# Reordering the weight sums of the paired gate tiles, freeing the raw weight buffer on a different semaphore, and loading the residual input in two parts

A Trainium2 kernel in raw Bass, reviewed for correctness before it was run.

## The reference

~~~python
import jax, jax.numpy as jnp
from jax import lax
import numpy as np
D_MODEL = 1024
BATCH = 1
SEQ = 512
DEPTH = 1
DEC_BATCH = 8
DEC_SEQ = 1
PAST_LEN = 4096
PAGE_SIZE = 128
N_HEADS_A = 4
DK_A = 128
DV_A = 256
MLSTM_CHUNK = 128
D_B = 1024
N_GROUPS_B = 4
DG_B = D_B // N_GROUPS_B
CHUNK_B = 128
D_FF = 2816
CONV_W = 3
EPS = 1e-6
P_IN = 2 * N_HEADS_A * DK_A + 2 * N_HEADS_A * DV_A + 2 * N_HEADS_A + 2 * D_B + 2 * D_MODEL
kernel_name = "hybrid_mlstm_gmlp_convffn_step"
def rmsnorm(x, g):
    xf = x.astype(jnp.float32)
    r = lax.rsqrt(jnp.mean(xf * xf, axis=-1, keepdims=True) + EPS)
    return (xf * r * g.astype(jnp.float32)).astype(x.dtype)
def split_in(z):
    sizes = (N_HEADS_A * DK_A, N_HEADS_A * DK_A, N_HEADS_A * DV_A, N_HEADS_A * DV_A,
             N_HEADS_A, N_HEADS_A, D_B, D_B, D_MODEL, D_MODEL)
    idx = np.cumsum(sizes)[:-1].tolist()
    return jnp.split(z, idx, axis=-1)
def mlstm_chunk(carry, q, k, v, ig, lf):
    C, n, m = carry
    L = q.shape[-2]
    causal = jnp.tril(jnp.ones((L, L), dtype=bool))
    b = jnp.cumsum(lf, axis=-1)
    logD = b[..., :, None] - b[..., None, :] + ig[..., None, :]
    logD = jnp.where(causal, logD, -jnp.inf)
    inter = b + m[..., None]
    m_t = jnp.maximum(inter, jnp.max(logD, axis=-1))
    Dmat = jnp.exp(logD - m_t[..., None])
    w_inter = jnp.exp(inter - m_t)
    s = jnp.einsum('nhtk,nhsk->nhts', q, k) * Dmat
    num = jnp.einsum('nhts,nhsv->nhtv', s, v) + w_inter[..., None] * jnp.einsum('nhvk,nhtk->nhtv', C, q)
    den = jnp.sum(s, axis=-1) + w_inter * jnp.einsum('nhk,nhtk->nht', n, q)
    h = num / jnp.maximum(jnp.abs(den), jnp.exp(-m_t))[..., None]
    m_new = m_t[..., -1]
    w_last = Dmat[..., -1, :]
    decay = w_inter[..., -1]
    C_new = decay[..., None, None] * C + jnp.einsum('nhs,nhsv,nhsk->nhvk', w_last, v, k)
    n_new = decay[..., None] * n + jnp.einsum('nhs,nhsk->nhk', w_last, k)
    return (C_new, n_new, m_new), h
def mlstm_branch(q, k, v, ig, lf, C, n, m):
    N, S = q.shape[0], q.shape[1]
    L = min(S, MLSTM_CHUNK)
    nc = S // L
    def to_chunks(t):
        t = t.astype(jnp.float32).reshape((N, nc, L) + t.shape[2:])
        t = jnp.moveaxis(t, 1, 0)
        return jnp.swapaxes(t, 2, 3)
    xs = (to_chunks(q), to_chunks(k), to_chunks(v), to_chunks(ig), to_chunks(lf))
    def step(carry, xc):
        return mlstm_chunk(carry, *xc)
    init = (C.astype(jnp.float32), n.astype(jnp.float32), m.astype(jnp.float32))
    (C, n, m), h = lax.scan(step, init, xs)
    h = jnp.swapaxes(jnp.moveaxis(h, 0, 1), 2, 3).reshape(N, S, N_HEADS_A * DV_A)
    return h, C, n, m
def spatial_gate(u, vn, w_s, b_s):
    N, S, _ = vn.shape
    L = min(S, CHUNK_B)
    nc = S // L
    vg = vn.reshape(N, nc, L, N_GROUPS_B, DG_B)
    causal = jnp.tril(jnp.ones((L, L), dtype=bool))
    w = jnp.where(causal, w_s[:, :L, :L], 0.0).astype(vn.dtype)
    mixed = jnp.einsum('gts,ncsgd->nctgd', w, vg) + b_s[:, :L].T[None, None, :, :, None].astype(vn.dtype)
    return u * mixed.reshape(N, S, D_B)
def layer(x, C, n, m, conv_buf, w_in, b_ig, b_fg, g1, g_v, w_s, b_s, w_a, w_b, w_o, g2, w_up, c_w, c_b, w_down):
    N, S, _ = x.shape
    xn = rmsnorm(x, g1)
    z = xn @ w_in
    q, k, v, o, ig, fg, u, vb, ga, gb = split_in(z)
    q = q.reshape(N, S, N_HEADS_A, DK_A)
    k = k.reshape(N, S, N_HEADS_A, DK_A) * (DK_A ** -0.5)
    v = v.reshape(N, S, N_HEADS_A, DV_A)
    ig = ig.astype(jnp.float32) + b_ig.astype(jnp.float32)
    lf = jax.nn.log_sigmoid(fg.astype(jnp.float32) + b_fg.astype(jnp.float32))
    h, C, n, m = mlstm_branch(q, k, v, ig, lf, C, n, m)
    y_a = (jax.nn.sigmoid(o) * h.astype(x.dtype)) @ w_a
    u = jax.nn.gelu(u)
    vn = rmsnorm(jax.nn.gelu(vb), g_v)
    y_b = spatial_gate(u, vn, w_s, b_s) @ w_b
    x = x + (jax.nn.sigmoid(ga) * y_a + jax.nn.sigmoid(gb) * y_b) @ w_o
    xn = rmsnorm(x, g2)
    up = xn @ w_up
    pad = jnp.concatenate([conv_buf.astype(up.dtype), up], axis=1)
    conv = c_b + c_w[0] * pad[:, 0:S]
    for j in range(1, CONV_W):
        conv = conv + c_w[j] * pad[:, j:j + S]
    a, gval = jnp.split(conv, 2, axis=-1)
    x = x + (jax.nn.silu(a) * gval) @ w_down
    return x, C, n, m, pad[:, -(CONV_W - 1):], vn
def setup_inputs(seed: int = 0) -> dict:
    key = jax.random.key(seed)
    ks = jax.random.split(key, 24)
    nrm = jax.random.normal
    f32 = jnp.float32
    inp = {}
    inp['x_prompt'] = nrm(ks[0], (BATCH, SEQ, D_MODEL), f32)
    inp['x_sample'] = nrm(ks[1], (DEC_BATCH, DEC_SEQ, D_MODEL), f32)
    inp['state_mlstm_C'] = 0.5 * nrm(ks[2], (DEPTH, DEC_BATCH, N_HEADS_A, DV_A, DK_A), f32)
    inp['state_mlstm_n'] = 0.5 * nrm(ks[3], (DEPTH, DEC_BATCH, N_HEADS_A, DK_A), f32)
    inp['state_mlstm_m'] = nrm(ks[4], (DEPTH, DEC_BATCH, N_HEADS_A), f32)
    inp['state_ffn_conv'] = nrm(ks[5], (DEPTH, DEC_BATCH, CONV_W - 1, 2 * D_FF), f32)
    inp['w_in'] = nrm(ks[6], (DEPTH, D_MODEL, P_IN), f32) * D_MODEL ** -0.5
    inp['b_igate'] = -1.0 + 0.1 * nrm(ks[7], (DEPTH, N_HEADS_A), f32)
    inp['b_fgate'] = 3.0 + 0.1 * nrm(ks[8], (DEPTH, N_HEADS_A), f32)
    inp['g_norm1'] = 1.0 + 0.05 * nrm(ks[9], (DEPTH, D_MODEL), f32)
    inp['g_vnorm'] = 1.0 + 0.05 * nrm(ks[10], (DEPTH, D_B), f32)
    inp['w_spatial'] = 0.5 * nrm(ks[11], (DEPTH, N_GROUPS_B, CHUNK_B, CHUNK_B), f32) * CHUNK_B ** -0.5
    inp['b_spatial'] = 1.0 + 0.1 * nrm(ks[12], (DEPTH, N_GROUPS_B, CHUNK_B), f32)
    inp['w_branch_a'] = nrm(ks[13], (DEPTH, N_HEADS_A * DV_A, D_MODEL), f32) * (N_HEADS_A * DV_A) ** -0.5
    inp['w_branch_b'] = nrm(ks[14], (DEPTH, D_B, D_MODEL), f32) * D_B ** -0.5
    inp['w_out'] = nrm(ks[15], (DEPTH, D_MODEL, D_MODEL), f32) * D_MODEL ** -0.5
    inp['g_norm2'] = 1.0 + 0.05 * nrm(ks[16], (DEPTH, D_MODEL), f32)
    inp['w_up'] = nrm(ks[17], (DEPTH, D_MODEL, 2 * D_FF), f32) * D_MODEL ** -0.5
    inp['conv_w'] = nrm(ks[18], (DEPTH, CONV_W, 2 * D_FF), f32) * CONV_W ** -0.5
    inp['conv_b'] = 0.02 * nrm(ks[19], (DEPTH, 2 * D_FF), f32)
    inp['w_down'] = nrm(ks[20], (DEPTH, D_FF, D_MODEL), f32) * D_FF ** -0.5
    inp['g_final'] = 1.0 + 0.05 * nrm(ks[21], (D_MODEL,), f32)
    return inp
def reference(x_prompt, x_sample, state_mlstm_C, state_mlstm_n, state_mlstm_m, state_ffn_conv,
              w_in, b_igate, b_fgate, g_norm1, g_vnorm, w_spatial, b_spatial, w_branch_a, w_branch_b,
              w_out, g_norm2, w_up, conv_w, conv_b, w_down, g_final):
    nb = x_prompt.shape[0]
    xp, xs = x_prompt, x_sample
    Cp_l, np_l, mp_l, cp_l = [], [], [], []
    Cs_l, ns_l, ms_l, cs_l, vs_l = [], [], [], [], []
    for l in range(DEPTH):
        params = (w_in[l], b_igate[l], b_fgate[l], g_norm1[l], g_vnorm[l], w_spatial[l], b_spatial[l],
                  w_branch_a[l], w_branch_b[l], w_out[l], g_norm2[l], w_up[l], conv_w[l], conv_b[l], w_down[l])
        C0 = jnp.zeros((nb, N_HEADS_A, DV_A, DK_A), jnp.float32)
        n0 = jnp.zeros((nb, N_HEADS_A, DK_A), jnp.float32)
        m0 = jnp.zeros((nb, N_HEADS_A), jnp.float32)
        cb0 = jnp.zeros((nb, CONV_W - 1, 2 * D_FF), xp.dtype)
        xp, Cp, npr, mp, cp, _ = layer(xp, C0, n0, m0, cb0, *params)
        xs, Cs, ns, ms, cs, vs = layer(xs, state_mlstm_C[l], state_mlstm_n[l], state_mlstm_m[l],
                                       state_ffn_conv[l], *params)
        Cp_l.append(Cp); np_l.append(npr); mp_l.append(mp); cp_l.append(cp)
        Cs_l.append(Cs); ns_l.append(ns); ms_l.append(ms); cs_l.append(cs); vs_l.append(vs)
    y_prompt = rmsnorm(xp, g_final)
    y_sample = rmsnorm(xs, g_final)
    return (y_prompt, y_sample,
            jnp.stack(Cp_l), jnp.stack(np_l), jnp.stack(mp_l), jnp.stack(cp_l),
            jnp.stack(Cs_l), jnp.stack(ns_l), jnp.stack(ms_l), jnp.stack(cs_l), jnp.stack(vs_l))
_drawn_inputs = setup_inputs
def setup_inputs(seed=0):
    import zlib
    import numpy as np
    out = dict(_drawn_inputs(seed))
    spreads = {}
    factors = {'conv_b': 4.364}
    for name, (base, spread) in spreads.items():
        noise = np.random.default_rng([zlib.crc32(name.encode()), seed]).standard_normal(out[name].shape)
        drawn = base * np.exp(spread * noise) if base else spread * noise
        out[name] = __import__('jax').numpy.asarray(drawn.astype(out[name].dtype))
    for name, factor in factors.items():
        out[name] = (out[name] * factor).astype(out[name].dtype)
    return out
~~~

## The kernel before

This version passed the check below.

Parts that the change does not touch are left out, as marked.

~~~python
from contextlib import ExitStack
import concourse.bass as bass
from concourse import mybir
F32 = mybir.dt.float32
F32R = mybir.dt.float32r
ALU = mybir.AluOpType
ACT = mybir.ActivationFunctionType
AX_X = mybir.AxisListType.X
P = 128
D_MODEL, SEQ, NB = 1024, 512, 8
NH, DK, DV = 4, 128, 256
NG, D_FF, CONV_W = 4, 2816, 3
EPS = 1e-6
TOK = SEQ + NB
HALF = TOK // 2
KT = D_MODEL // P
NC = SEQ // P
FT = D_FF // P
DVA = DV + 1
BIG = -3.0e38
S_FIRST = 0
S_GATE = 2
S_VB = 1
S_Q = S_VB + 8
S_U = S_Q + NH
S_K = S_U + 8
S_V = S_K + NH
S_O = S_V + 8
S_BY = S_O + 8
S_AY = S_BY + 16
S_WO = S_AY + 16
S_UP = S_WO + 8
S_DN = S_UP + 2 * FT
DN_CUTS = (0, 8, 15, 22)
N_SLOTS = S_DN + 3 * KT
PARTS = (slice(0, 280), slice(280, TOK))
Y_DVE = (5, 6)
CH = 120
XN_AT = ((), (), (), (), (0, 1), (2, 3), (4, 5), (6, 7))
WARM = 10
GW = 64
W_CUTS = (0, 2, 4, 8)
PLAIN = 4
HW = KT * P // 2
B_VB, B_SP, B_K, B_V, B_UNIT = 0, 8, 16, 20, 28
ROWB = 2 * NH * DK
ROW = ROWB + 4 * NH
# ... lines 48 to 56 left out
def hybrid_layer(nc, ins, outs):
    with ExitStack() as ctx:
        base = nc.sbuf_base + 64 - nc.sbuf_base % 64
        ARENA = 190528
        fence = ctx.enter_context(nc.sbuf_tensor("arena", [P, (ARENA + 64) // 4], F32))
# ... lines 62 to 64 left out
        def sb(name, shape, dt=F32):
            return ctx.enter_context(nc.sbuf_tensor(name, shape, dt))
        def sem(name):
            return ctx.enter_context(nc.semaphore(name))
        XB = KT * TOK * 4
# ... lines 70 to 107 left out
        LAST = (DN_CUTS[3] - DN_CUTS[2]) * P
# ... lines 109 to 132 left out
        assert Q0 + 41152 <= 165952
        xres = at("xres", [P, KT, TOK], Q0)
        th = at("th", [P, 4, KT // 2, HALF], Q0, F32R)
        tl = at("tl", [P, 4, KT // 2, HALF], Q0 + XB, F32R)
# ... lines 137 to 208 left out
        out_ps = [ctx.enter_context(nc.psum_tensor(f"out{t}", [P, 2, 512], F32)) for t in range(2)]
        trp = [ctx.enter_context(nc.psum_tensor(f"trp{t}", [P, NC, P], F32)) for t in range(2)]
        aux = ctx.enter_context(nc.psum_tensor("aux", [P, 2, 512], F32))
# ... lines 212 to 214 left out
        class Pair:
# ... lines 216 to 225 left out
            def place(self, w, f):
                return w[self.t0 if f % 4 < 2 else self.t1][:, (f % 2) * HW:(f % 2 + 1) * HW]
        pairs_w = [Pair(q) for q in range((KT - PLAIN) // 2)]
        def vb_slot(j):
            return At(S_FIRST + j if j < 2 else S_VB + j)
        def piece(q):
            return slice(W_CUTS[q] * P, W_CUTS[q + 1] * P)
        scratch = nc.dram_tensor("scratch", (NB, ROW), F32).ap()
        maxima = nc.dram_tensor("maxima", (NH, SEQ), F32).ap()
# ... lines 235 to 261 left out
        w_lo = sem("w_lo")
        done = sem("slots_done")
        evac = [sem(f"bank_emptied{t}") for t in range(2)]
        tr_done = sem("transposed")
# ... lines 266 to 310 left out
        s_m = sem("merged_lo")
        s_xres = sem("residual_loaded")
        s_bt = sem("x_combinations")
        s_th = sem("x_combinations_hi")
        s_tl = sem("x_combinations_lo")
        s_sw = sem("weight_sums")
        s_ch = sem("factor_hi")
        s_pl = sem("factor_lo")
        s_pd = sem("products_done")
        s_pc = sem("product_copied")
# ... lines 321 to 364 left out
        def _(sp):
            def load(n, src, width=KT * P):
                p = n.c % 2
                if n.c >= 2:
                    sp.wait_ge(w_lo, n(-1))
                sp.dma_start(raw[p][:, 0:width], src).then_inc(w_loaded[p], 16)
            def load_slots(first, last):
                with sp.Fori(0, (last - first) // 2) as i:
                    for t in range(2):
                        n = At(first + t, i, 2)
                        load(n, wp[n()])
                if (last - first) % 2:
                    load(At(last - 1), wp[last - 1])
            wp = ins["w_slots"]
            def first_load(q):
                sp.dma_start(raw_pair[:, :, piece(q)], wp[1:3, :, piece(q)].rearrange("t p c -> p t c")).then_inc(s_fw[q], 16)
            def load_x(k):
                sp.dma_start(x0[:, k, :], ins["x_all"][:, k, :]).then_inc(s_x[k], 16)
            sp.dma_start(gains[:, :, :], ins["gains"]).then_inc(s_g, 16)
            first_load(0)
            first_load(1)
            load_x(3)
            load_x(4)
            for t in range(2):
                sp.dma_start(raw[t][:, piece(2)], wp[1 + t][:, piece(2)]).then_inc(w_loaded[t], 16)
            for k in range(5, KT):
                load_x(k)
            sp.dma_start(gb[:, :], ins["gate_b"]).then_inc(s_const, 16)
            load(At(S_GATE), wp[0])
            load_slots(3, S_K)
            sp.wait_ge(s_xn, KT)
            for b in range(4):
                sp.dma_start(c_ring[:, b, :, :], ins["C_state"][b]).then_inc(s_cl[b], 16)
                load(At(S_K + b), wp[S_K + b])
            load_slots(S_V, S_O)
            sp.wait_ge(s_scr, 16)
            sp.dma_start(sc[:, :, :], scratch[:, ROWB:ROW].unsqueeze(0).broadcast_to([P, NB, 4 * NH])).then_inc(s_scal, 16)
            def load_row(b):
                sp.dma_start(rows[b % 4][:, :], scratch[b:b + 1, 0:ROWB].broadcast_to([P, ROWB])).then_inc(s_bc[b % 4], 16)
            for b in range(3):
                load_row(b)
                load(At(S_O + b), wp[S_O + b])
            sp.wait_ge(tr_done, B_UNIT)
            load_row(3)
            load(At(S_O + 3), wp[S_O + 3])
            for b in range(NB):
                t = b % 4
                sp.wait_ge(s_cn, b + 2)
                sp.dma_start(outs["C_sample"][b], c_ring[:, t, :, :]).then_inc(s_cs[t], 16)
                load(At(S_O + 4 + b), wp[S_O + 4 + b])
                if b + 4 < NB:
                    load_row(b + 4)
                    sp.wait_ge(s_cs[t], 16)
                    sp.dma_start(c_ring[:, t, :, :], ins["C_state"][b + 4]).then_inc(s_cl[t], 16)
            load_slots(S_O + 4 + NB, S_AY + 2 * PLAIN)
            for pr in pairs_w:
                n0, n1, n2, n3 = pr.n
                load(n0, wp[n0.c])
                load(n1, wp[n0.c + 2])
                sp.wait_ge(s_pl, 7 * pr.q + 2)
                sp.dma_start(raw[pr.t0][:, :], wp[n0.c + 1]).then_inc(w_loaded[pr.t0], 16)
                sp.wait_ge(s_pl, 7 * pr.q + 7)
                sp.dma_start(raw[pr.t1][:, :], wp[n0.c + 3]).then_inc(w_loaded[pr.t1], 16)
            load_slots(S_WO, S_DN)
            with sp.Fori(0, KT // 2) as i:
                for s in range(6):
                    a, b = DN_CUTS[s % 3], DN_CUTS[s % 3 + 1]
                    load(At(S_DN + s, i, 6), ins["w_dn"][i * 2 + s // 3, :, a * P:b * P], (b - a) * P)
            def store_y(a, j0, j1):
                sp.dma_start(outs["y"][:, j0:j1, PARTS[a]], y[:, j0:j1, PARTS[a]]).then_inc(s_yout, 16)
            sp.wait_ge(s_y, Y_DVE[0])
            store_y(0, 0, Y_DVE[0])
            sp.wait_ge(s_yp, KT - Y_DVE[0])
            store_y(0, Y_DVE[0], KT)
            for j0, j1 in ((0, 1), (1, 3), (3, 5), (5, Y_DVE[1])):
                sp.wait_ge(s_y, Y_DVE[0] + j1)
                store_y(1, j0, j1)
            sp.wait_ge(s_yout, 16 * 8)
        @block.scalar
        def _(act):
            def A(out, in_, func=ACT.Copy, **kw_):
                return act.activation(out, in_, func, **kw_)
            def split(n, width=KT * P):
                p = n.c % 2
                act.wait_ge(w_loaded[p], n.half(1) * 16)
                if n.c >= 2:
                    act.wait_ge(done, n())
                A(whi[p][:, 0:width], raw[p][:, 0:width]).then_inc(w_hi, 1)
            def ready(n):
                act.wait_ge(done, n(2))
            def apart():
                act.wait_ge(done, 1)
            def both(t):
                return t.rearrange("p (a b) -> p a b", a=2)
            def out2(n):
# ... lines 460 to 464 left out
            for k in range(3):
                act.dma_start(x0[:, k, :], ins["x_all"][:, k, :]).then_inc(s_x[k], 16)
            act.wait_ge(s_init, 1)
            table_of_sqrt()
# ... lines 469 to 481 left out
            for k in range(KT):
                if k == 4:
                    act.wait_ge(w_loaded[0], 32)
                    act.wait_ge(done, At(S_GATE)())
                    A(gate_cols(whi[0]), gate_cols(raw[0])).then_inc(w_hi, 1)
                    A(both(ftmp[0][:, :]), out2(At(S_FIRST))).then_inc(evac[0], 1)
# ... lines 488 to 552 left out
            for t in range(2):
                u_step(0, t, True)
            with act.Fori(1, 4) as i:
                for t in range(2):
                    u_step(i, t)
# ... lines 558 to 608 left out
            A(srt[:, 4:7, :], srt[:, 4:7, :], ACT.Exp).then_inc(s_sge, 1)
            with act.Fori(1, 4) as i:
                for t in range(2):
                    v_step(i, t)
            v_side(3, 1)
            def o_step(i, t):
# ... lines 615 to 625 left out
                A(both(so[:, b, :]), out2(n), ACT.Sigmoid).then_inc(evac[n.c % 2], 1)
            with act.Fori(0, 2) as i:
                for t in range(4):
                    o_step(i, t)
            act.wait_ge(s_p, 1)
            A(hah[:, :, SEQ:TOK], so[:, :, SEQ:TOK]).then_inc(s_hah, 1)
            with act.Fori(0, NC) as c:
                for t in range(4):
                    n = At(S_BY + t, c, 4)
# ... lines 635 to 655 left out
            def first_factors_hi(pr):
                act.wait_ge(w_loaded[pr.t0], pr.n[0].half(1) * 16)
                act.wait_ge(done, pr.n[0]())
                factor_hi(pr, 0)
                factor_hi(pr, 1)
            def next_factors_hi(pr):
                act.wait_ge(done, pr.n[1]())
                act.wait_ge(s_sw, 4 * pr.q + 4)
                factor_hi(pr, 2)
                factor_hi(pr, 3)
            def ay_plain(i):
                n = At(S_AY + 2 * i)
                last = i == PLAIN - 1
                if last:
                    first_factors_hi(pairs_w[0])
                else:
                    split(n.plus(2))
# ... lines 673 to 677 left out
                if last:
                    next_factors_hi(pairs_w[0])
                else:
                    split(n.plus(3))
# ... lines 682 to 685 left out
            def ay_pair(pr):
# ... lines 687 to 706 left out
                A(ftmp[1][:, :], ftmp[1][:, :], ACT.Sigmoid).then_inc(s_gs, 1)
                last = pr is pairs_w[-1]
                if last:
                    split(At(S_WO))
                else:
                    first_factors_hi(pairs_w[q + 1])
                merged_hi(pr.j)
                if last:
                    split(At(S_WO + 1))
                else:
                    next_factors_hi(pairs_w[q + 1])
                merged_hi(pr.j + 1)
            for i in range(PLAIN):
                ay_plain(i)
            for pr in pairs_w:
                ay_pair(pr)
            with act.Fori(0, KT // 2) as i:
                for t in range(2):
                    n = At(S_WO + t, i, 2)
# ... lines 726 to 749 left out
            up_step(0, True)
            with act.Fori(1, FT - 1) as i:
                up_step(i)
            up_step(FT - 1, last=True)
# ... lines 754 to 766 left out
            def dn_result(i, t):
# ... lines 768 to 772 left out
                A(xg[:, j, :], x1[:, j, :], scale=gains[:, 3, bass.ds(j, 1)])
            with act.Fori(0, KT // 2 - 1) as i:
                for t in range(2):
                    dn_tile(i, t)
# ... lines 777 to 806 left out
        def _(dve):
            TT, TS, STT = dve.tensor_tensor, dve.tensor_scalar, dve.scalar_tensor_tensor
# ... lines 809 to 813 left out
            def ready(n):
                dve.wait_ge(done, n(2))
            def both(t):
                return t.rearrange("p (a b) -> p a b", a=2)
            def out2(n):
                return out_ps[n.c % 2][:, :, 0:HALF]
            dve.memset(eps[:, :], EPS).then_inc(done, 1)
            dve.memset(mrun[:, :], 0.0).then_inc(s_init, 1)
            dve.memset(ones[:, :], 1.0).then_inc(evac[0], 1)
# ... lines 823 to 1012 left out
            R = lambda r: srt[:, r, :]
# ... lines 1014 to 1055 left out
            low(At(S_V + 5))
            with dve.Fori(2, 4) as i:
                for t in range(2):
                    low(At(S_V + t + 2, i, 2))
# ... lines 1060 to 1066 left out
            def o_step(i, t):
# ... lines 1068 to 1075 left out
                low(At(S_O + t + 2, i, 4))
            with dve.Fori(0, 2) as i:
                for t in range(4):
                    o_step(i, t)
# ... lines 1080 to 1088 left out
            TT(hal[:, :, SEQ:TOK], so[:, :, SEQ:TOK], hah[:, :, SEQ:TOK].bitcast(F32), ALU.subtract).then_inc(s_hal, 1)
            with dve.Fori(0, NC) as c:
                for t in range(4):
                    n = At(S_BY + t, c, 4)
# ... lines 1093 to 1117 left out
                part = (slice(None), slice(k0, k0 + KT // 2), cols)
                TT(tf[:, r, :, :], xh[part].bitcast(F32), xl[part].bitcast(F32), ALU.add)
            def x_difference(r, r0, r1):
                TT(tf[:, r, :, :], tf[:, r0, :, :], tf[:, r1, :, :], ALU.subtract).then_inc(s_bt, 1)
            def x_combination_low(r):
                dve.wait_ge(s_th, r + 1)
                TT(tl[:, r, :, :], tf[:, r, :, :], th[:, r, :, :].bitcast(F32), ALU.subtract).then_inc(s_tl, 1)
            def branch_gated(n, j, g):
                ready(n)
                TT(both(ftmp[g][:, :]), both(ftmp[g][:, :]), out2(n), ALU.mult).then_inc(evac[n.c % 2], 1)
                dve.drain()
                TT(merged[:, j, :], merged[:, j, :], ftmp[g][:, :], ALU.add).then_inc(s_ms, 1)
            def merged_low(j):
                dve.wait_ge(s_mh, j + 1)
                TT(ml[:, j, :], merged[:, j, :], mh[:, j, :].bitcast(F32), ALU.subtract).then_inc(s_m, 1)
            def factor_low(pr, f):
                dve.wait_ge(s_ch, 7 * pr.q + f + 1)
                TT(pr.place(wlo, f), pr.factor[f], pr.place(whi, f).bitcast(F32), ALU.subtract).then_inc(s_pl, 1)
            def weight_sums(pr):
                for n in pr.n[0:2]:
                    dve.wait_ge(w_loaded[n.c % 2], n.half(1) * 16)
                TT(wsum[:, 0, :], pr.a21, pr.a22, ALU.add).then_inc(s_sw, 1)
                dve.drain()
                TT(wsum[:, 1, :], wsum[:, 0, :], pr.a11, ALU.subtract).then_inc(s_sw, 1)
                TT(wsum[:, 2, :], pr.a11, pr.a21, ALU.subtract).then_inc(s_sw, 1)
                dve.drain()
                TT(wsum[:, 3, :], pr.a12, wsum[:, 1, :], ALU.subtract).then_inc(s_sw, 1)
            def first_gate_sum(pr):
                dve.wait_ge(s_pc, pr.q + 1)
                dve.wait_ge(s_pd, 6 * pr.q + 2)
                TT(ftmp[0][:, 0:HALF], gtmp[:, 0, :], pr.d, ALU.add).then_inc(s_c2, 1)
            def ay_plain(i):
                n = At(S_AY + 1 + 2 * i)
                last = i == PLAIN - 1
                if last:
                    weight_sums(pairs_w[0])
                    factor_low(pairs_w[0], 0)
                    factor_low(pairs_w[0], 1)
                else:
                    low(n.plus(1))
                if i == 0:
                    x_sum(0, 0, 0)
                    x_sum(1, 0, 1)
                    x_sum(2, KT // 2, 1)
                if i == 1:
                    dve.drain()
                    x_difference(2, 2, 0)
                    dve.drain()
                    x_difference(3, 3, 2)
                if i == 2:
                    x_combination_low(2)
                    x_combination_low(3)
                evacuated(dve, n.plus(-1))
                branch_gated(n, i, 0)
                if last:
                    factor_low(pairs_w[0], 2)
                    factor_low(pairs_w[0], 3)
                    first_gate_sum(pairs_w[0])
                else:
                    low(n.plus(2))
                merged_low(i)
                if i == 0:
                    x_sum(3, KT // 2, 0)
                    dve.drain()
                    x_difference(0, 1, 0)
                    x_difference(1, 2, 1)
                if i == 1:
                    x_combination_low(0)
                    x_combination_low(1)
            def ay_pair(pr):
                q, (n0, n1, n2, n3) = pr.q, pr.n
                factor_low(pr, 4)
                factor_low(pr, 5)
                factor_low(pr, 6)
                dve.wait_ge(s_pd, 6 * q + 4)
                TT(gtmp[:, 2, :], gtmp[:, 0, :], pr.b, ALU.add).then_inc(s_u2, 1)
                dve.drain()
                TT(gtmp[:, 1, :], gtmp[:, 2, :], pr.c, ALU.add)
                dve.wait_ge(s_pd, 6 * q + 5)
                dve.drain()
                TT(ftmp[0][:, HALF:TOK], gtmp[:, 1, :], pr.a, ALU.add).then_inc(s_c2, 1)
                dve.wait_ge(s_nh, q + 1)
                TT(wlo[pr.t0][:, 0:HW], raw[pr.t0][:, 0:HW], whi[pr.t0][:, 0:HW].bitcast(F32), ALU.subtract).then_inc(s_nl, 1)
                dve.wait_ge(s_pd, 6 * q + 6)
                TT(gtmp[:, 2, :], gtmp[:, 2, :], pr.d, ALU.add)
                dve.drain()
                TT(ftmp[1][:, HALF:TOK], gtmp[:, 2, :], pr.a, ALU.add).then_inc(evac[pr.t0], 1)
                dve.wait_ge(w_hi, n2(1))
                TT(wlo[pr.t0][:, HW:], raw[pr.t0][:, HW:], whi[pr.t0][:, HW:].bitcast(F32), ALU.subtract).then_inc(w_lo, 3)
                ready(n1)
                TT(ftmp[1][:, 0:HALF], gtmp[:, 2, :], pr.b, ALU.add).then_inc(evac[pr.t1], 1)
                low(n3)
                last = pr is pairs_w[-1]
                dve.wait_ge(s_gs, 3 * q + 2)
                branch_gated(n2, pr.j, 0)
                if last:
                    low(At(S_WO))
                    merged_low(pr.j)
                else:
                    weight_sums(pairs_w[q + 1])
                    factor_low(pairs_w[q + 1], 0)
                    merged_low(pr.j)
                    factor_low(pairs_w[q + 1], 1)
                branch_gated(n3, pr.j + 1, 1)
                if last:
                    low(At(S_WO + 1))
                else:
                    factor_low(pairs_w[q + 1], 2)
                    factor_low(pairs_w[q + 1], 3)
                    first_gate_sum(pairs_w[q + 1])
                merged_low(pr.j + 1)
            for i in range(PLAIN):
                ay_plain(i)
            for pr in pairs_w:
                ay_pair(pr)
            dve.wait_ge(s_xres, 16)
            with dve.Fori(0, KT // 2) as i:
                for t in range(2):
                    n = At(S_WO + t, i, 2)
                    j = i * 2 + t
                    ready(n)
                    TT(both(x1[:, j, :]), out2(n), both(xres[:, j, :]), ALU.add).then_inc(evac[n.c % 2], 1)
                    dve.drain()
                    dve.nop().then_inc(s_x1, 1)
                    low(n.plus(2))
                    dve.wait_ge(s_x2h, i * 2 + (t + 1))
                    STT(x2l[:, j, :], x1[:, j, :], gains[:, 2, bass.ds(j, 1)], x2h[:, j, :].bitcast(F32),
                        ALU.mult, ALU.subtract).then_inc(s_x2, 1)
            def hidden_low(i):
                dve.wait_ge(s_ah, i + 1)
                TT(actl[:, i, :], silu[:, :], acth[:, i, :].bitcast(F32), ALU.subtract).then_inc(s_al, 1)
            def up_step(i, first=False, last=False):
                for t in range(2):
                    n = At(S_UP + t, i, 2)
                    f = i * 2 + t
                    if first and t == 0:
                        dve.memset(up[0][:, 0:2], 0.0)
                        dve.memset(up[1][:, 0:2], 0.0)
                        dve.wait_ge(s_std2, 1)
                        dve.reciprocal(rbc2[:, :], rbc2[:, :])
                        low(n.plus(2))
                        dve.drain()
                    ready(n)
                    if not first:
                        dve.wait_ge(s_nc, i * 2 + (t - 1))
                    TT(both(up[t][:, 2:2 + TOK]), out2(n), both(rbc2[:, :]), ALU.mult).then_inc(evac[n.c % 2], 1)
                    dve.drain()
                    dve.nop().then_inc(s_up, 1)
                    if t == 0 and not first:
                        hidden_low(i - 1)
                    if not (first and t == 0):
                        low(n.plus(2), (DN_CUTS[t + 1] - DN_CUTS[t]) * P if last else KT * P)
                    STT(conv[t][:, SEQ:TOK], up[t][:, 2 + SEQ:2 + TOK], cwb[:, f, 2:3], sconv[:, f, :], ALU.mult, ALU.add)
                    dve.wait_ge(s_tap, i * 2 + (t + 1))
                    STT(conv[t][:, 0:SEQ], up[t][:, 1:1 + SEQ], cwb[:, f, 1:2], conv[t][:, 0:SEQ], ALU.mult, ALU.add)
                    dve.drain()
                    STT(conv[t][:, 0:SEQ], up[t][:, 0:SEQ], cwb[:, f, 0:1], conv[t][:, 0:SEQ], ALU.mult, ALU.add)\
                        .then_inc(s_cv, 1)
                dve.drain()
                dve.wait_ge(s_sil, i + 1)
                TT(silu[:, :], silu[:, :], conv[1][:, :], ALU.mult).then_inc(s_pr, 1)
            dve.wait_ge(s_scv, 1)
            up_step(0, True)
            with dve.Fori(1, FT - 1) as i:
                up_step(i)
            up_step(FT - 1, last=True)
# ... lines 1284 to 1288 left out
            def dn_tile(i, t, last=False):
# ... lines 1290 to 1294 left out
                j = i * 2 + t
                dve.wait_ge(done, At(S_DN + 3 * t + 2, i, 6)(2))
                bank = (S_DN + t) % 2
                o = out_ps[bank][:, :, 0:HALF]
# ... lines 1299 to 1304 left out
            dve.memset(acc[:, :], 0.0).then_inc(s_accf, 1)
            with dve.Fori(0, KT // 2 - 1) as i:
                for t in range(2):
                    dn_tile(i, t)
# ... lines 1309 to 1335 left out
        def _(pool):
# ... lines 1337 to 1345 left out
            pool.wait_ge(s_r1, 1)
            pool.wait_ge(done, At(S_VB + 2)(2))
            for k in range(KT):
                pool.tensor_tensor(x0[:, k, :], x0[:, k, :], rbc1[:, :], ALU.mult).then_inc(s_xr, 1)
            pool.memset(acct[:, :, :], 0.0).then_inc(s_mp, 1)
            pool.dma_start(ws[:, :, :], ins["w_sT"]).then_inc(s_ws, 16)
            pool.dma_start(gvrow[:, :], ins["g_vrow"].broadcast_to([P, D_MODEL])).then_inc(s_cp, 16)
            pool.dma_start(bs[:, :, :].rearrange("p g t -> p (g t)"), ins["b_s"].broadcast_to([P, NG * P])).then_inc(s_cp, 16)
            pool.dma_start(w00[:, :], ins["w_s00"].broadcast_to([P, NG])).then_inc(s_cp, 16)
            pool.wait_ge(s_ws, 16)
            pool.affine_select(out=ws[:, :, :], in_=ws[:, :, :], compare_op=ALU.is_ge, fill=0.0, base=0,
                               pattern=[[0, NG], [1, P]], channel_multiplier=-1).then_inc(s_tri, 1)
            def squares(jt, t):
# ... lines 1359 to 1363 left out
                pool.drain()
            with pool.Fori(0, 3) as i:
                for t in range(2):
                    squares(At(B_VB + t, i, 2), t)
# ... lines 1368 to 1380 left out
            pool.wait_ge(s_hbl, 9)
            pool.dma_start(n_s[:, :], ins["n_state"]).then_inc(s_ss, 16)
            pool.dma_start(srt[:, 2, :], ins["m_state"]).then_inc(s_ss, 16)
            pool.dma_start(outs["v_sample"], gvs[:, :, :]).then_inc(s_out, 16)
            pool.wait_ge(s_gcd, 1)
            pool.memset(v_tok[:, :, :, DV:DVA], 1.0)
            pool.dma_start(outs["m_prompt"], mrun[:, NC:NC + 1]).then_inc(s_out, 16)
            pool.wait_ge(s_srd, 1)
            pool.dma_start(scratch, srows[:, :]).then_inc(s_scr, 16)
            pool.dma_start(outs["n_sample"], n_s[:, :]).then_inc(s_nst, 16)
            pool.dma_start(outs["m_sample"], srt[:, 3, :]).then_inc(s_out, 16)
            pool.wait_ge(s_nst, 16)
            pool.wait_ge(s_scr, 16)
            for b in range(NB):
                t = b % 4
                pool.wait_ge(s_bc[t], (b // 4 + 1) * 16)
                pool.wait_ge(s_cl[t], (b // 4 + 1) * 16)
                if b >= 2:
                    pool.wait_ge(s_cn, b)
                pair = lambda a: a.rearrange("p (h a) k -> p h a k", h=NH)
                pool.tensor_tensor(pair(tq[b % 2][:, :, :]), pair(c_ring[:, t, :, :]),
                                   rows[t][:, 512:1024].rearrange("p (h k) -> p h k", h=NH).unsqueeze(2)
                                   .broadcast_to([P, NH, 2, DK]), ALU.mult).then_inc(s_tq, 1)
            pool.wait_ge(s_cn, NB)
            def stage_unit(c, t, first=False):
                if not (first and t < 2):
                    pool.wait_ge(s_unit, c * 4 + (t - 1))
                span = bass.ds(c * P, P) if not isinstance(c, int) else slice(c * P, (c + 1) * P)
                pool.tensor_copy(sds[t % 2][:, :], sd[:, t, c, :])
                pool.tensor_copy(qs[t % 2][:, :], qT[:, t, span])
                pool.tensor_tensor(kw[t % 2][:, :], k_tok[:, c, t, :], wlast[:, c, t:t + 1].broadcast_to([P, P]), ALU.mult)\
                    .then_inc(s_stg, 1)
            for t in range(4):
                stage_unit(0, t, True)
            with pool.Fori(1, NC) as c:
                for t in range(4):
                    stage_unit(c, t)
            pool.wait_ge(s_st, NC * NH + 1)
            pool.dma_start(outs["state"], state[:, :, :]).then_inc(s_out, 16)
            pool.wait_ge(done, pairs_w[-1].n[1](2))
            pool.dma_start(xres[:, :, :], ins["x_all"]).then_inc(s_xres, 16)
            pool.wait_ge(done, S_WO + 1)
            pool.dma_start(cst[:, :, :, :], ins["conv_state"]).then_inc(s_ffl, 16)
            pool.dma_start(cwb[:, :, :], ins["conv_wb"]).then_inc(s_ffl, 16)
            pool.wait_ge(s_ffl, 32)
            pool.dma_start(outs["conv_old"], cst[:, :, 1, :]).then_inc(s_out, 16)
            wb = lambda k: cwb[:, :, k:k + 1].broadcast_to([P, 2 * FT, NB])
            pool.tensor_tensor(sconv[:, :, :], cst[:, :, 0, :], wb(0), ALU.mult)
            pool.tensor_tensor(sct[:, :, :], cst[:, :, 1, :], wb(1), ALU.mult)
            pool.drain()
            pool.tensor_tensor(sconv[:, :, :], sconv[:, :, :], wb(3), ALU.add)
            pool.drain()
            pool.tensor_tensor(sconv[:, :, :], sconv[:, :, :], sct[:, :, :], ALU.add).then_inc(s_scv, 1)
            pool.memset(acc[:, :], 0.0)
            pool.drain()
            for j in range(KT):
                pool.wait_ge(s_x1, j + 1)
                pool.tensor_tensor(sqa[:, :], x1[:, j, :], x1[:, j, :], ALU.mult)
                pool.drain()
                pool.tensor_tensor(acc[:, :], acc[:, :], sqa[:, :], ALU.add)
                pool.drain()
            pool.nop().then_inc(s_acc, 1)
            with pool.Fori(0, FT) as i:
                for t in range(2):
                    pool.wait_ge(s_up, i * 2 + (t + 1))
                    pool.tensor_copy(nconv[:, i * 2 + t, :], up[t][:, SEQ:2 + TOK]).then_inc(s_nc, 1)
            pool.wait_ge(s_nc, 2 * FT)
            pool.dma_start(outs["conv_new"], nconv[:, :, :]).then_inc(s_out, 16)
            for a, h in enumerate(PARTS):
                pool.wait_ge(s_rf, a + 1)
                for j in range(Y_DVE[a], KT):
                    pool.wait_ge(s_xg, 1 if j < KT - 1 else a + 2)
                    pool.tensor_tensor(y[:, j, h], xg[:, j, h], rbcf[:, h], ALU.mult).then_inc(s_yp, 1)
            for t in range(4):
                pool.wait_ge(s_cs[t], 32)
            pool.wait_ge(s_out, 16 * 6)
        @block.tensor
        def _(pe):
            def MM(*a, **k):
                return pe.matmul(*a, **k)
            def tile(n, hi, lo, k0=0, nk=KT, bank=None, use=None, start=True, stop=True, mid=None, mid_at=3, each=None, end=None):
# ... lines 1462 to 1466 left out
                for k in range(nk):
# ... lines 1468 to 1475 left out
                    if k == mid_at and mid is not None:
                        mid()
                m.then_inc(done, 1)
                if end is not None:
                    end()
# ... lines 1481 to 1499 left out
            def first_pair():
# ... lines 1501 to 1523 left out
                for t in range(2):
                    for k in range(5, KT):
# ... lines 1526 to 1528 left out
                        m = part(t, k, wlo[t], xuh)
                    m.then_inc(done, 1)
            def gate_tile():
                pe.wait_ge(w_lo, At(S_GATE)(1))
                pe.wait_ge(evac[0], At(S_GATE).half(1))
                for k in range(KT):
# ... lines 1535 to 1538 left out
                    if k == 5:
                        square_sums()
                m.then_inc(done, 1)
            first_pair()
            gate_tile()
# ... lines 1544 to 1570 left out
            for t in range(2):
                tile(At(S_U + t), xh, xl, end=lambda: spatial(0, t))
            with pe.Fori(1, 4) as i:
                for t in range(2):
                    tile(At(S_U + t, i, 2), xh, xl, end=lambda: spatial(i, t))
# ... lines 1576 to 1595 left out
            tile(At(S_V + 1), xh, xl, mid=lambda: transposes(At(B_V), At(S_V)), end=sample_rows)
            with pe.Fori(1, 4) as i:
                for t in range(2):
                    tile(At(S_V + t, i, 2), xh, xl,
                         mid=lambda: transposes(At(B_V + t - 1, i, 2), At(S_V + t - 1, i, 2)))
            tile(At(S_O), xh, xl, mid=lambda: transposes(At(B_V + 7), At(S_V + 7)))
            tile(At(S_O + 1), xh, xl)
            with pe.Fori(1, 4) as i:
                for t in range(2):
                    tile(At(S_O + t, i, 2), xh, xl)
# ... lines 1606 to 1626 left out
            for t in range(4):
                by_tile(0, t, True)
            with pe.Fori(1, NC) as c:
                for t in range(4):
                    by_tile(c, t)
            with pe.Fori(0, PLAIN) as i:
                tile(At(S_AY, i, 2), xh, xl)
                pe.wait_ge(s_hal, NC * NH + 1)
                tile(At(S_AY + 1, i, 2), hah, hal)
            def product(pr, f, o, x_hi, x_lo):
                pe.wait_ge(s_pl, 7 * pr.q + f + 1)
                wh, wl = pr.place(whi, f), pr.place(wlo, f)
                for k in range(KT // 2):
# ... lines 1640 to 1649 left out
            def gate_pair(pr):
# ... lines 1651 to 1662 left out
                pe.wait_ge(s_u2, q + 1)
                product(pr, 6, pr.b, *x_combination(3)).then_inc(done, 2)
            def branch_tile(pr):
                n = pr.n[2]
                pe.wait_ge(s_nl, pr.q + 1)
                pe.wait_ge(evac[pr.t0], n.half(1))
                for k in range(KT):
# ... lines 1670 to 1672 left out
                    for wt, x in ((whi[pr.t0], hah), (whi[pr.t0], hal), (wlo[pr.t0], hah)):
                        for a in range(2):
                            m = MM(out_ps[pr.t0][:, a, 0:HALF], wt[:, w], x[:, k, a * HALF:(a + 1) * HALF],
                                   start=k == 0 and wt is whi[pr.t0] and x is hah, stop=k == KT - 1 and wt is wlo[pr.t0])
                m.then_inc(done, 1)
            for pr in pairs_w:
                gate_pair(pr)
                branch_tile(pr)
                tile(pr.n[3], hah, hal)
            tile(At(S_WO), mh, ml, each=s_m)
            tile(At(S_WO + 1), mh, ml)
            with pe.Fori(1, 4) as i:
                for t in range(2):
                    tile(At(S_WO + t, i, 2), mh, ml)
# ... lines 1687 to 1692 left out
            tile(At(S_UP + 1), x2h, x2l)
            with pe.Fori(1, FT) as i:
                for t in range(2):
                    tile(At(S_UP + t, i, 2), x2h, x2l)
# ... lines 1697 to 1728 left out
            dn_pair(0, True)
            with pe.Fori(1, KT // 2 - 1) as i:
                dn_pair(i)
            dn_pair(3, count=3)
# ... lines 1733 to 1749 left out
_OUTS = {
# ... lines 1751 to 1754 left out
def kernel(**inputs):
# ... lines 1756 to 1778 left out
    w_dn = a["w_down"][0].reshape(FT, P, KT, P).transpose(2, 1, 0, 3).reshape(KT, P, FT * P)
    x_all = np.concatenate([a["x_prompt"][0], a["x_sample"][:, 0]], axis=0).T.reshape(KT, P, TOK)
    cols = lambda v: v.reshape(KT, P).T
    order = [f for j in range(FT) for f in (j, FT + j)]
    ff = lambda v: v.reshape(v.shape[:-1] + (2 * FT, P))[..., order, :]
    conv_wb = np.concatenate([ff(a["conv_w"][0]), ff(a["conv_b"])], axis=0).transpose(2, 1, 0)
    arrays = {
        "w_slots": np.stack(slots), "w_dn": w_dn, "x_all": x_all.transpose(1, 0, 2),
        "gains": np.stack([cols(a["g_norm1"][0]), cols(a["g_vnorm"][0]), cols(a["g_norm2"][0]), cols(a["g_final"])], axis=1),
        "gate_b": np.stack([a["b_igate"][0], a["b_fgate"][0]], axis=1),
# ... lines 1789 to 1794 left out
    nc = bacc.Bacc("TRN2", target_bir_lowering=False, num_devices=1)
    feed, ins, outs = {}, {}, {}
    for name, v in arrays.items():
        v = np.ascontiguousarray(v)
        feed[f"in_{name}"] = v
        ins[name] = nc.dram_tensor(f"in_{name}", v.shape, mybir.dt.from_np(v.dtype), kind="ExternalInput").ap()
    for name, shape in _OUTS.items():
        outs[name] = nc.dram_tensor(f"out_{name}", shape, F32, kind="ExternalOutput").ap()
    hybrid_layer(nc, ins, outs)
    r = run(nc, [feed], core_ids=[0]).results[0]
    r = {name: np.asarray(r[f"out_{name}"]) for name in _OUTS}
# ... lines 1806 to 1819 left out
~~~

## The change

In the seven-product stage the Vector engine now forms the low parts of factors 0 and 1 before the weight sums. SP can then refill `raw[pr.t0]` as soon as `s_sw` shows that the sums are finished. The reload of `x_all` into `xres` is cut into a small part, needed by the first two output tiles, and a large part issued after the last branch tile, which leaves DMA bandwidth to the weights in between. The `w_out` step on the Vector engine becomes a function: trip 0 runs after the first part has landed, and trips 1 to 3 run after the second.

~~~diff
--- before.py
+++ after.py
@@ -420,9 +420,9 @@
             for pr in pairs_w:
                 n0, n1, n2, n3 = pr.n
                 load(n0, wp[n0.c])
                 load(n1, wp[n0.c + 2])
-                sp.wait_ge(s_pl, 7 * pr.q + 2)
+                sp.wait_ge(s_sw, 4 * pr.q + 4)
                 sp.dma_start(raw[pr.t0][:, :], wp[n0.c + 1]).then_inc(w_loaded[pr.t0], 16)
                 sp.wait_ge(s_pl, 7 * pr.q + 7)
                 sp.dma_start(raw[pr.t1][:, :], wp[n0.c + 3]).then_inc(w_loaded[pr.t1], 16)
             load_slots(S_WO, S_DN)
@@ -1149,11 +1149,11 @@
             def ay_plain(i):
                 n = At(S_AY + 1 + 2 * i)
                 last = i == PLAIN - 1
                 if last:
-                    weight_sums(pairs_w[0])
                     factor_low(pairs_w[0], 0)
                     factor_low(pairs_w[0], 1)
+                    weight_sums(pairs_w[0])
                 else:
                     low(n.plus(1))
                 if i == 0:
                     x_sum(0, 0, 0)
@@ -1213,12 +1213,12 @@
                 if last:
                     low(At(S_WO))
                     merged_low(pr.j)
                 else:
+                    factor_low(pairs_w[q + 1], 0)
+                    factor_low(pairs_w[q + 1], 1)
                     weight_sums(pairs_w[q + 1])
-                    factor_low(pairs_w[q + 1], 0)
                     merged_low(pr.j)
-                    factor_low(pairs_w[q + 1], 1)
                 branch_gated(n3, pr.j + 1, 1)
                 if last:
                     low(At(S_WO + 1))
                 else:
@@ -1229,10 +1229,9 @@
             for i in range(PLAIN):
                 ay_plain(i)
             for pr in pairs_w:
                 ay_pair(pr)
-            dve.wait_ge(s_xres, 16)
-            with dve.Fori(0, KT // 2) as i:
+            def wo_step(i):
                 for t in range(2):
                     n = At(S_WO + t, i, 2)
                     j = i * 2 + t
                     ready(n)
@@ -1242,8 +1241,13 @@
                     low(n.plus(2))
                     dve.wait_ge(s_x2h, i * 2 + (t + 1))
                     STT(x2l[:, j, :], x1[:, j, :], gains[:, 2, bass.ds(j, 1)], x2h[:, j, :].bitcast(F32),
                         ALU.mult, ALU.subtract).then_inc(s_x2, 1)
+            dve.wait_ge(s_xres, 16)
+            wo_step(0)
+            dve.wait_ge(s_xres, 32)
+            with dve.Fori(1, KT // 2) as i:
+                wo_step(i)
             def hidden_low(i):
                 dve.wait_ge(s_ah, i + 1)
                 TT(actl[:, i, :], silu[:, :], acth[:, i, :].bitcast(F32), ALU.subtract).then_inc(s_al, 1)
             def up_step(i, first=False, last=False):
@@ -1417,9 +1421,11 @@
                     stage_unit(c, t)
             pool.wait_ge(s_st, NC * NH + 1)
             pool.dma_start(outs["state"], state[:, :, :]).then_inc(s_out, 16)
             pool.wait_ge(done, pairs_w[-1].n[1](2))
-            pool.dma_start(xres[:, :, :], ins["x_all"]).then_inc(s_xres, 16)
+            pool.dma_start(xres[:, 0:2, :], ins["x_all"][:, 0:2, :]).then_inc(s_xres, 16)
+            pool.wait_ge(done, pairs_w[-1].n[3](2))
+            pool.dma_start(xres[:, 2:KT, :], ins["x_all"][:, 2:KT, :]).then_inc(s_xres, 16)
             pool.wait_ge(done, S_WO + 1)
             pool.dma_start(cst[:, :, :, :], ins["conv_state"]).then_inc(s_ffl, 16)
             pool.dma_start(cwb[:, :, :], ins["conv_wb"]).then_inc(s_ffl, 16)
             pool.wait_ge(s_ffl, 32)
~~~

## The check

The check is the build for the chip, then a run in the instruction-level simulator with its race detector on. The run must end, and the outputs must be finite and agree with the reference within bounds. The ways it can end:

A. it passes
B. a data race: two accesses to the same memory (SBUF, PSUM or DRAM) that nothing orders, a PSUM bank conflict among them
C. a semaphore race: a wait that different increments can meet, or an increment or clear that is not ordered with a wait and can change what the wait sees
D. deadlock or hang: instructions wait on each other for ever, whether the build finds the cycle, the simulator stops, or the run times out
E. NaN or inf turns up in an output or on the way
F. wrong values: finite, but they differ from the reference by more than the check allows
G. a read of memory that was never written or still holds another tile's data, or an access out of bounds
H. the build refuses the kernel: no space, an operand or instruction that the hardware rules do not allow, or a check of the builder such as low-precision accumulation
I. the chip stops the program with an error

## The review, before the run

**`raw[pr.t0]` refilled after `s_sw >= 4q+4`.** The buffer holds the first gate tile of the pair.
- Its readers are `factor_hi` 0 and 1 on ACT, `factor_low` 0 and 1, and `weight_sums`. `first_factors_hi` waits only for `w_loaded[pr.t0]` and `done`, not for `s_sw`: factors 0 and 1 are raw halves and need no sum.
- The Vector order is now `factor_low` 0, `factor_low` 1, then the sums. `factor_low(1)` waits for `s_ch >= 7q+2`, so the ACT reads are behind it. The fourth `s_sw` increment comes after two drains.
- The old wait on `s_pl >= 7q+2` had already released the buffer before factors 2 to 6, so they do not read it. The new wait covers the same readers. Safe.

**`w_loaded`.** The second load into each raw buffer still follows every wait on the first. For `t0` this goes through `s_ch`, the sums and `s_sw`. For `t1` it goes through `s_pl >= 7q+7`. Safe.

**Deadlock in the new order.**
- `factor_low` 0 and 1 need `first_factors_hi`, which needs only the load of n0 and the tile two before it. ACT runs it before `merged_hi(pr.j)` and before its own `s_sw` wait.
- The load of the next pair's n1 needs `w_lo` from `low(n3)`, which comes earlier in `ay_pair`. For pair 0 it needs the `low(n.plus(2))` of `ay_plain(2)`.
- `merged_low(pr.j)` still follows `branch_gated(n2, ...)`. No cycle.

**`wsum`.** It is overwritten for pair q+1 after `factor_low(pr, 6)`, which waited for the ACT readers. The two inner drains are kept. Safe.

**`xres` over `th`.** Both start at Q0 and span 16640 bytes per partition. The first DMA waits for `pairs_w[-1].n[1](2)`. Product 6 reaches that count with `then_inc(done, 2)`, so the last PE read of `th` is over. The second DMA is later still: `n[3]` is slot `S_WO - 1`, so its wait is `done >= S_WO + 1`, equal to the next Pool wait. PE does not need `xres` to get there. No hang and no overwrite hazard.

**`wo_step`.** `wo_step(0)` passes a Python integer, as `up_step(0, True)` already does with `At`. Trips 0 and 1 to 3 cover j = 0 to 7 once. The parts `0:2` and `2:KT` match j = 0, 1 and j = 2 to 7. Values and shapes are unchanged.

**`s_xres` deserves the least trust.** Two Pool DMAs now add 16 each to one semaphore, and the Vector engine waits for 16 and later for 32.
- Between the two issues Pool waits only on `done`, which counts PE tiles. Nothing waits for the first transfer to land, and nothing makes the second issue follow the Vector wait for 16.
- That Vector wait follows `branch_gated(n3, ...)`, hence `done >= S_WO + 1`. This is the same event that releases the second DMA, so the wait and the second DMA's increments are concurrent.
- The Trainium skill's page "DMA: Bandwidth & Descriptors" says that a DMA's 16 increments come from engines that finish independently. With two DMAs in flight on one semaphore, early increments of the later one can fill the earlier one's count. Being on the same queue does not keep the later one's increments behind all of the earlier one's. A value of 16 could be 12 from the first and 4 from the second, with part of `xres[:, 0:2, :]` still missing.
- By timing the first part, about 0.53 MB, probably lands during the two branch tiles, so the values would likely be right. A detector working from ordering would still object.
- The rest of the visible code avoids this pattern. `s_x[k]`, `s_fw[q]`, `s_bc[t]` and `s_cl[t]` are split per transfer or ring slot. The visible waits on `s_ffl`, `s_out` and `s_yout` are for the full total only. `s_xres >= 16` is the only visible partial wait with another increment free to arrive.

The 32 wait is a full total and is sound. A second semaphore, or a Pool wait for `s_xres >= 16` before the second `dma_start`, would close the gap. What stays open is whether the detector takes one queue's DMAs as completing in order.

Chances: A 0.27, B 0.05, C 0.61, D 0.02, E 0.01, F 0.01, G 0.01, H 0.02, I 0.00.

Forecast: C

## The result

The version failed with a semaphore race.

~~~text
SemaphoreRace: DVE (I-2733) waits for semaphore $197 residual_loaded >= 16, which can be met by Pool (I-3354) (incremented it to 16) and also by Pool (I-3356) (incremented it to 32): on hardware the wait may pass after either.
~~~

## The repair

A later version passed the same check. Against the failing version:

~~~diff
--- before.py
+++ after.py
@@ -304,18 +304,19 @@
         s_rd = sem("unit_denominator")
         s_ht = sem("unit_transposed")
         s_p = sem("ha_product")
         s_hah = sem("ha_hi")
         s_hal = sem("ha_lo")
         s_ms = sem("merged_sum")
         s_mh = sem("merged_hi")
         s_m = sem("merged_lo")
         s_xres = sem("residual_loaded")
+        s_xrest = sem("residual_rest_loaded")
         s_bt = sem("x_combinations")
         s_th = sem("x_combinations_hi")
         s_tl = sem("x_combinations_lo")
         s_sw = sem("weight_sums")
         s_ch = sem("factor_hi")
         s_pl = sem("factor_lo")
         s_pd = sem("products_done")
         s_pc = sem("product_copied")
         s_u2 = sem("first_product_sum")
@@ -1238,19 +1239,19 @@
                     TT(both(x1[:, j, :]), out2(n), both(xres[:, j, :]), ALU.add).then_inc(evac[n.c % 2], 1)
                     dve.drain()
                     dve.nop().then_inc(s_x1, 1)
                     low(n.plus(2))
                     dve.wait_ge(s_x2h, i * 2 + (t + 1))
                     STT(x2l[:, j, :], x1[:, j, :], gains[:, 2, bass.ds(j, 1)], x2h[:, j, :].bitcast(F32),
                         ALU.mult, ALU.subtract).then_inc(s_x2, 1)
             dve.wait_ge(s_xres, 16)
             wo_step(0)
-            dve.wait_ge(s_xres, 32)
+            dve.wait_ge(s_xrest, 16)
             with dve.Fori(1, KT // 2) as i:
                 wo_step(i)
             def hidden_low(i):
                 dve.wait_ge(s_ah, i + 1)
                 TT(actl[:, i, :], silu[:, :], acth[:, i, :].bitcast(F32), ALU.subtract).then_inc(s_al, 1)
             def up_step(i, first=False, last=False):
                 for t in range(2):
                     n = At(S_UP + t, i, 2)
                     f = i * 2 + t
@@ -1418,19 +1419,19 @@
                 stage_unit(0, t, True)
             with pool.Fori(1, NC) as c:
                 for t in range(4):
                     stage_unit(c, t)
             pool.wait_ge(s_st, NC * NH + 1)
             pool.dma_start(outs["state"], state[:, :, :]).then_inc(s_out, 16)
             pool.wait_ge(done, pairs_w[-1].n[1](2))
             pool.dma_start(xres[:, 0:2, :], ins["x_all"][:, 0:2, :]).then_inc(s_xres, 16)
             pool.wait_ge(done, pairs_w[-1].n[3](2))
-            pool.dma_start(xres[:, 2:KT, :], ins["x_all"][:, 2:KT, :]).then_inc(s_xres, 16)
+            pool.dma_start(xres[:, 2:KT, :], ins["x_all"][:, 2:KT, :]).then_inc(s_xrest, 16)
             pool.wait_ge(done, S_WO + 1)
             pool.dma_start(cst[:, :, :, :], ins["conv_state"]).then_inc(s_ffl, 16)
             pool.dma_start(cwb[:, :, :], ins["conv_wb"]).then_inc(s_ffl, 16)
             pool.wait_ge(s_ffl, 32)
             pool.dma_start(outs["conv_old"], cst[:, :, 1, :]).then_inc(s_out, 16)
             wb = lambda k: cwb[:, :, k:k + 1].broadcast_to([P, 2 * FT, NB])
             pool.tensor_tensor(sconv[:, :, :], cst[:, :, 0, :], wb(0), ALU.mult)
             pool.tensor_tensor(sct[:, :, :], cst[:, :, 1, :], wb(1), ALU.mult)
             pool.drain()
~~~

## Which parts matter

Each of these was run through the same check:

- only the part of the repair at lines 313 to 313 (from `s_bt = sem("x_combinations")`) of the failing version: failed with a semaphore race, as before
- the repair without its part at lines 1247 to 1247 (from `dve.wait_ge(s_xres, 32)`) of the failing version: deadlocked ("DeadlockException: Deadlock detected! / simulate(): machine quiescent with 6 timeline(s) still parked — deadlock: /   core 0 I-2751: parked on SemWait { wait: SyncWait { sync_type: semaphore, id: 197, ant_name: Some("residual_loaded"), wait_mode: sem_ge_imm, wait_value: Some(32), wait_reg: None }, receive_overhead_ns: 11 }")
- the repair without its part at lines 1427 to 1427 (from `pool.dma_start(xres[:, 2:KT, :], ins["x_all"][:, 2:KT, :]).then_inc(s_`) of the failing version: failed with a semaphore race, as before

## Why

**The fault.** The change cuts the residual load in two and lets both parts count on one semaphore:

`pool.dma_start(xres[:, 0:2, :], ins["x_all"][:, 0:2, :]).then_inc(s_xres, 16)`
`pool.dma_start(xres[:, 2:KT, :], ins["x_all"][:, 2:KT, :]).then_inc(s_xres, 16)`

The Vector engine waits for half of that total with `dve.wait_ge(s_xres, 16)`, and then for all of it with `dve.wait_ge(s_xres, 32)`. The first wait is meant to say that `xres[:, 0:2, :]` has landed. It says that only if the second DMA cannot add to `s_xres` before the first transfer has landed, and only the first increment can meet it if the second is held until the wait has passed.

Nothing provides either order. Between the two issues Pool waits on `done` alone, at `pairs_w[-1].n[3](2)`. With `PLAIN = 4` and two pairs, that tile is slot S_AY + 15 = S_WO − 1, so the count is S_WO + 1. The Vector engine reaches its own wait after `branch_gated(n3, pr.j + 1, 1)`, whose `ready(n)` waits for the same count. One PE tile thus releases both sides, and Pool waits neither for the Vector engine nor for its own first transfer.

The counts are 0 + 16 = 16 after the first DMA and 16 + 16 = 32 after the second. These are the two increments of the message: "incremented it to 16" and "incremented it to 32". Both satisfy `>= 16`, and neither is ordered against the wait. The version before had one DMA and one wait for 16, so only one increment could meet it.

**The repair.** It adds `s_xrest`, moves the second DMA's increment to it, and changes the second wait to `dve.wait_ge(s_xrest, 16)`. Each wait then asks for the full 16 of exactly one transfer. This is a cure: 16 on `s_xres` can only mean that the first part has landed.

The runs of parts decide the roles:
- The declaration alone still races, because it moves no increment.
- Without the DMA line, both transfers still add to `s_xres`, and the race stays. Its new wait on `s_xrest` would also have no increment behind it, but that outcome was not reported.
- Without the wait line, the run deadlocks. In Pool's code the first DMA comes before the second; in the Vector engine's code the wait for 16 and `wo_step(0)` come before the wait for 32. The second DMA now counts on `s_xrest`, so `residual_loaded` stops at 16 and the wait for 32 is never met. This is a missing increment, not a cycle.

So the DMA line removes the race, and the wait line keeps the count reachable.

**Not involved.** The repair leaves the `s_pl` to `s_sw` change, the moved `weight_sums` and the split into `wo_step` as they were, and that version passed.

**Not settled.** No run shows whether any value would have been wrong. The message gives instruction numbers, not lines; the match rests on the semaphore's name and the two counts.

## On a chip

The fault could do harm on a chip: the Trainium skill's page "DMA: Bandwidth & Descriptors" says that increments from two DMAs in flight on one semaphore can mix, and reports stale reads measured on trn2 from that cause. Here `wo_step(0)` could then add bytes left over from `th`, which shares the address Q0, instead of the residual. The first part has the last two branch tiles in which to land, so the harm may be rare; no chip run is shown.

## The review in hindsight

The review was right and placed the fault exactly. The deciding step was to ask what releases each side: "This is the same event that releases the second DMA, so the wait and the second DMA's increments are concurrent." It had already noted that Pool has no wait for the first transfer between its two issues.

Its open question, whether the detector takes one queue's DMAs as completing in order, is answered only in part: sharing a queue gave no exemption here, but the message does not say whether the two transfers are taken as completing in order.

The review says that a second semaphore "or a Pool wait for `s_xres >= 16` before the second `dma_start`, would close the gap." The second semaphore is the repair that passed. The Pool wait would make the first part's data safe: the second DMA could not add to `s_xres` before the first transfer has landed. It was not run.

## What to carry to other kernels

When one DMA is cut into several, give each part that is waited for separately its own semaphore, or show that the later part cannot be issued until the earlier part has landed or the earlier wait has passed. A wait for part of a shared semaphore's total is the place to look: list every increment that could reach it and name the instruction that holds the others back. Issuing from the same engine, or waiting on an unrelated counter between the issues, is not such an order. When an increment moves to a new semaphore, move its wait too, or the old count may never be reached.
